# A change to a kernel

A Trainium2 kernel in Tile. Each change is traced through the code before it is run; then its result is given, and at the end why.

## The inputs

From the reference program:

~~~python
D_MODEL = 1024
BATCH = 1
SEQ = 1024
DEPTH = 2
N_A = DEPTH // 2
N_B = DEPTH - N_A
N_META = 16
A_EXPAND = 128
A_HEADS = D_MODEL // A_EXPAND
A_DV = D_MODEL // A_HEADS
A_CHUNK = 64
B_HEADS = 16
B_HDIM = D_MODEL // B_HEADS
Q_BLOCK = 128
FG_BIAS_INIT = 2.0
D_FF = ((8 * D_MODEL // 3 + 63) // 64) * 64
CONV_W = 3
EPS = 1e-6
kernel_name = "yoco_hgrn2_fox_hybrid"
_drawn_inputs = setup_inputs
def setup_inputs(seed: int = 0) -> dict:
    key = jax.random.key(seed)
    ks = jax.random.split(key, 16)
    D = D_MODEL
    def nrm(k, shape, scale):
        return jax.random.normal(k, shape, jnp.float32) * scale
    return {
        "x": nrm(ks[0], (BATCH, SEQ, D), 1.0),
        "meta_tokens": nrm(ks[1], (N_META, D), 1.0),
        "norm_gains": 1.0 + nrm(ks[2], (DEPTH, 4, D), 0.05),
        "a_w_in": nrm(ks[3], (N_A, D, 4 * D), D ** -0.5),
        "a_lb_logits": nrm(ks[4], (N_A + 1, D), 0.1),
        "a_head_norm": 1.0 + nrm(ks[5], (N_A, D), 0.05),
        "a_w_out": nrm(ks[6], (N_A, D, D), D ** -0.5),
        "kv_norm": 1.0 + nrm(ks[7], (D,), 0.05),
        "kv_w": nrm(ks[8], (D, 2 * D + B_HEADS), D ** -0.5),
        "fg_b": FG_BIAS_INIT + nrm(ks[9], (B_HEADS,), 0.1),
        "b_w_q": nrm(ks[10], (N_B, D, D), D ** -0.5),
        "b_w_out": nrm(ks[11], (N_B, D, D), D ** -0.5),
        "ffn_w_up": nrm(ks[12], (DEPTH, D, 2 * D_FF), D ** -0.5),
        "ffn_conv": nrm(ks[13], (DEPTH, CONV_W, 2 * D_FF), CONV_W ** -0.5),
        "ffn_w_down": nrm(ks[14], (DEPTH, D_FF, D), D_FF ** -0.5),
    }
def setup_inputs(seed=0):
    import zlib
    import numpy as np
    out = dict(_drawn_inputs(seed))
    spreads = {}
    factors = {}
    for name, (base, spread) in spreads.items():
        noise = np.random.default_rng([zlib.crc32(name.encode()), seed]).standard_normal(out[name].shape)
        drawn = base * np.exp(spread * noise) if base else spread * noise
        out[name] = __import__('jax').numpy.asarray(drawn.astype(out[name].dtype))
    for name, factor in factors.items():
        out[name] = (out[name] * factor).astype(out[name].dtype)
    return out
~~~

## The kernel

This version passes the check below. Lines that stand in the diff are not repeated here, as marked.

~~~python
from contextlib import ExitStack
import concourse.bass as bass
import concourse.tile as tile
from concourse import mybir
from concourse.masks import make_identity
from concourse._compat import with_exitstack
F32 = mybir.dt.float32
F32R = mybir.dt.float32r
BF16 = mybir.dt.bfloat16
I8 = mybir.dt.int8
U32 = mybir.dt.uint32
AF = mybir.ActivationFunctionType
ALU = mybir.AluOpType
AX = mybir.AxisListType
PSUM = bass.MemoryType.PSUM
P = 128
D = 1024
KT = D // P
NMETA = 16
SEQ = 1024
T = NMETA + SEQ
HEADS = 8
CH = 64
NPAIR = SEQ // (2 * CH)
DFF = 2752
FT = (DFF + P - 1) // P
EPS = 1e-6
BLK_A = [(0, 348), (348, 346), (694, 346)]
BLK_B = [(14, 342), (356, 342), (698, 342)]
# ... lines 30 to 38 stand in the diff
    nc = tc.nc
    A, V, G, PE = nc.scalar, nc.vector, nc.gpsimd, nc.tensor
    cst = ctx.enter_context(tc.tile_pool(name="cst", bufs=1))
    ar = ctx.enter_context(tc.tile_pool(name="ar", bufs=1))
    sm = ctx.enter_context(tc.tile_pool(name="sm", bufs=1))
    ps = ctx.enter_context(tc.tile_pool(name="ps", bufs=1, space=PSUM))
    cnt = [0]
    def nm(s):
        cnt[0] += 1
        return f"{s}_{cnt[0]}"
    def unit(i, name, dt=F32):
# ... lines 50 to 63 stand in the diff
    nc.sync.dma_start(gsb, gains)
    hg = cst.tile([P, KT], F32, name="hg")
    nc.sync.dma_start(hg, head_g)
    lb2 = cst.tile([P, 2, KT], F32, name="lb2")
    nc.sync.dma_start(lb2, lbl)
    cw = cst.tile([P, 2, 2 * FT - 1, 3], F32, name="cw")
    nc.sync.dma_start(cw, convw)
    lmx = cst.tile([P, KT], F32, name="lmx")
    V.tensor_max(lmx, lb2[:, 0], lb2[:, 1])
    for j in range(2):
        V.tensor_sub(lb2[:, j], lb2[:, j], lmx)
    A.activation(lb2, lb2, AF.Exp)
    V.tensor_add(lmx, lb2[:, 0], lb2[:, 1])
    V.reciprocal(lmx, lmx)
    V.tensor_mul(lmx, lb2[:, 0], lmx)
    fa = cst.tile([P, KT], F32, name="fa")
    V.tensor_scalar(fa, lmx, -0.5, 0.5, ALU.mult, ALU.add)
    nfa = cst.tile([P, KT], F32, name="nfa")
    V.tensor_scalar(nfa, fa, -1.0, None, ALU.mult)
    fb = cst.tile([P, KT], F32, name="fb")
    V.tensor_add(fb, fa, lmx)
    def split(hi, lo, src):
        A.copy(hi, src)
        V.tensor_sub(lo, src, f(hi))
    class Weights:
        def __init__(self, raws, slots):
            self.raws, self.slots, self.r, self.s = raws, slots, 0, 0
        def load(self, parts, name):
            raw = unit(self.raws[self.r % len(self.raws)], "raw")
            self.r += 1
            a, b = self.slots[self.s % len(self.slots)]
# ... lines 95 to 102 stand in the diff
            r3 = lambda raw: raw[:, :D].rearrange("p (k c) -> p k c", c=P)
            raw, wh, wl = self.load(
                lambda raw: [(r3(raw)[:, :, i * n:(i + 1) * n], w[:, c0:c0 + n].rearrange("(k p) c -> p k c", p=P))
                             for i, c0 in enumerate(c0s)], name)
            if gain is not None:
                G.tensor_mul(r3(raw), r3(raw), gain.unsqueeze(2).to_broadcast([P, KT, P]))
            with tc.high_priority(offset=OFF):
                split(wh[:, :D], wl[:, :D], raw[:, :D])
            return lambda kt: (wh[:, kt * P:(kt + 1) * P], wl[:, kt * P:(kt + 1) * P])
        def rows(self, w, r0, n=P, name="w"):
            raw, wh, wl = self.load(lambda raw: [(raw[:n, :D], w[r0:r0 + n, :])], name)
            with tc.high_priority(offset=OFF):
                split(wh[:n, :D], wl[:n, :D], raw[:n, :D])
            return lambda ot: (wh[:n, ot * P:(ot + 1) * P], wl[:n, ot * P:(ot + 1) * P])
    def mm3(pt, pairs, sl):
        n = len(pairs)
        for j, ((wh, wl), (xh, xl)) in enumerate(pairs):
            PE.matmul(pt, wh, xh[:, sl], start=(j == 0), stop=False)
            PE.matmul(pt, wh, xl[:, sl], start=False, stop=False)
            PE.matmul(pt, wl, xh[:, sl], start=False, stop=(j == n - 1))
    def proj(w, x, blocks, tag="pj"):
        for t0, n in blocks:
            pt = psum(tag)[:, :n]
            sl = slice(t0, t0 + n)
            mm3(pt, [(w(kt), x[kt]) for kt in range(KT)], sl)
# ... lines 128 to 145 stand in the diff
    def post(acc, m, sl, gpost, res, keep, pre=None):
        n = sl.stop - sl.start
        r1 = rstd_of(acc)
# ... lines 149 to 155 stand in the diff
            dst = keep(kt, sl)
            nc.sync.dma_start(dst, mk[:, n - dst.shape[-1]:])
            if pre is not None:
                split_gain(pre[1][kt], mk, pre[0], kt, sl)
                acc = sumsq(acc, mk)
        if pre is not None:
            rstd_of(acc, pre[2][:, sl])
    def split_gain(x, src, g, kt, sl):
        xh, xl = x[0][:, sl], x[1][:, sl]
        if g is None:
            return split(xh, xl, src)
        g = gsb[:, g, kt:kt + 1]
        A.mul(xh, src, g)
        V.scalar_tensor_tensor(xl, src, g, f(xh), ALU.mult, ALU.subtract)
    def dump(us, sl=slice(0, T)):
        dv = dbg.rearrange("(k p) t -> p k t", p=P)
        for kt in range(KT):
# ... lines 173 to 192 stand in the diff
    V.memset(smask[:, NMETA:T].rearrange("p (c t) -> p c t", t=CH)[:, :, 0:1], 0.0)
    cmask = cst.tile([P, 4, P], I8, name="cmask")
    G.memset(cmask, 1)
    G.affine_select(cmask, cmask, pattern=[[0, 4], [1, P]], compare_op=ALU.is_ge, fill=0, base=0, channel_multiplier=-1)
    V.memset(cmask[0:CH, :, CH:P], 0)
    at = unit(44, "at")
    G.memset(at, 0.0)
    ssb = cst.tile([P, NPAIR + 1], F32, name="ssb")
    V.memset(ssb, 1.0)
    o_u = [None] * HEADS
    t3 = lambda u: u[:, :D].rearrange("p (j v) -> p j v", v=P)
    pr = lambda j: slice(NMETA + j * P, NMETA + (j + 1) * P)
    def head(h):
        s_u = unit(33, "s")
        lf = unit(34, "lf")
        b_u = unit(35, "b")
# ... lines 209 to 224 stand in the diff
        V.tensor_scalar(s_u, s_u, nfa[:, hs], fa[:, hs], ALU.mult, ALU.add)
        V.tensor_tensor_scan(b_u, smask, lf, 0.0, ALU.mult, ALU.add)
        V.tensor_sub(d_u[:, :NMETA], b_u[:, NMETA - 1:NMETA].to_broadcast([P, NMETA]), b_u[:, :NMETA])
        dv = d_u[:, NMETA:].rearrange("p (c t) -> p c t", t=CH)
        bv = b_u[:, NMETA:].rearrange("p (c t) -> p c t", t=CH)
        V.tensor_sub(dv, bv[:, :, CH - 1:CH].to_broadcast([P, 2 * NPAIR, CH]), bv)
        eb = lf
        A.activation(eb, b_u, AF.Exp)
        A.activation(b_u, b_u, AF.Exp, scale=-1.0)
        A.activation(d_u, d_u, AF.Exp)
        for pt, sl in proj(W.cols(w_in, [2 * D + h * P]), hn, BLK_A):
            V.tensor_mul(vT[:, sl], pt, r0[:, sl])
        V.tensor_mul(b_u, b_u, s_u)
        V.tensor_mul(d_u, d_u, s_u)
        ki, ko = b_u, d_u
# ... lines 240 to 246 stand in the diff
            PE.transpose(pm[:NMETA, :P], src[:, :NMETA], ident)
            A.copy(mt[:, j], pm[:NMETA, :P])
            for b4 in range(2):
                pt = psum("g")
                for j4 in range(4):
                    PE.transpose(pt[:, j4 * P:(j4 + 1) * P], src[:, pr(4 * b4 + j4)], ident)
                A.copy(dst[:, 4 * b4:4 * b4 + 4].rearrange("p j v -> p (j v)"), pt)
        decay = sm.tile([P, 2 * NPAIR + 1], F32, tag="decay", name=nm("decay"))
        V.tensor_copy(decay[:, 0:1], eb[:, NMETA - 1:NMETA])
        V.tensor_copy(decay[:, 1:], eb[:, NMETA:].rearrange("p (c t) -> p c t", t=CH)[:, :, CH - 1])
        pm = psum("g")
        PE.matmul(pm[:NMETA, :NMETA], ki[:, :NMETA], qi[:, :NMETA], start=True, stop=True)
        V.memset(am, 0.0)
        V.copy_predicated(am, cmask[:NMETA, 0, :NMETA], pm[:NMETA, :NMETA])
        for b4 in range(2):
            pt = psum("g")
            for j4 in range(4):
                s = pr(4 * b4 + j4)
                PE.matmul(pt[:, j4 * P:(j4 + 1) * P], ki[:, s], qi[:, s], start=True, stop=True)
            V.copy_predicated(at[:, 512 * b4:512 * b4 + 512], cmask.rearrange("p j c -> p (j c)"), pt)
        atv = t3(at)
        pm = psum("g")
        PE.matmul(pm[:, :P], mt[:, 1], mt[:, 0], start=True, stop=True)
# ... lines 270 to 276 stand in the diff
            if q4 == 0:
                pd = [psum("pd") for _ in range(2)]
                po = psum("po")
            oc = slice(q4 * P, (q4 + 1) * P)
            for c in range(2):
                if 2 * j + c < 15:
                    cs = slice(c * CH, (c + 1) * CH)
                    PE.matmul(pd[c][:, oc], kt_[cs, j], vt[cs, j], start=True, stop=True)
            PE.matmul(po[:, oc], atv[:, j], vt[:, j], start=True, stop=False)
            for c in range(2):
                n = 2 * j + c
                tk = slice(NMETA + n * CH, NMETA + (n + 1) * CH)
                PE.matmul(po[c * CH:(c + 1) * CH, oc], qi[:, tk], S[:, n % 8], start=False, stop=True)
                if n < 15:
                    V.scalar_tensor_tensor(S[:, (n + 1) % 8], S[:, n % 8], decay[:, n + 1:n + 2], pd[c][:, oc],
                                           ALU.mult, ALU.add)
# ... lines 293 to 299 stand in the diff
        A.activation(sq[:NMETA, 0], om, AF.Square)
        V.tensor_reduce(ss[:NMETA, NPAIR:], sq[:NMETA, 0], AX.X, ALU.add)
        A.activation(ss, ss, AF.Sqrt, scale=1.0 / P, bias=eps)
        V.reciprocal(ss, ss)
        V.tensor_mul(on, on, ss[:, :NPAIR].unsqueeze(2).to_broadcast([P, NPAIR, P]))
        V.tensor_scalar(om, om, ss[:NMETA, NPAIR:], None, ALU.mult)
        o_u[h] = unit(16 + h, f"o{h}")
        def out(pt, sl):
            V.scalar_tensor_tensor(o_u[h][:, sl], pt, hg[:, hs], sg[:, sl], ALU.mult, ALU.mult)
        pm = psum("g")
        PE.transpose(pm[:, :NMETA], om, ident[:NMETA, :NMETA])
        out(pm[:, :NMETA], slice(0, NMETA))
        for b4 in range(2):
            pt = psum("g")
            for j4 in range(4):
                PE.transpose(pt[:, j4 * P:(j4 + 1) * P], on[:, 4 * b4 + j4], ident)
            out(pt, slice(NMETA + 512 * b4, NMETA + 512 * b4 + 512))
    V.tensor_scalar(hg, hg, 0.5, None, ALU.mult)
    for h in range(HEADS):
        head(h)
    if stage == 1:
        return dump(o_u)
    def mixer_out(o, w, blocks, WW, oh, ol, mix, done):
        ou = [None] * KT
        def part(kts):
            ws = {}
            for kt in kts:
                ou[kt] = (unit(oh[kt], f"oh{kt}", F32R), unit(ol[kt], f"ol{kt}", F32R))
                a, b = blocks[0][0], blocks[-1][0] + blocks[-1][1]
                split(ou[kt][0][:, a:b], ou[kt][1][:, a:b], o(kt)[:, a:b])
                ws[kt] = WW.rows(w, kt * P)
            return ws
        ws = part(range(4))
        mx = [None] * KT
        for ot in range(KT):
            mx[ot] = unit(mix[ot], f"mix{ot}")
            for t0, n in blocks:
                pt, sl = psum("pj")[:, :n], slice(t0, t0 + n)
                mm3(pt, [(ws[kt](ot), ou[kt]) for kt in range(4)], sl)
                A.copy(mx[ot][:, sl], pt)
        ws = part(range(4, 8))
        for t0, n in blocks:
            sl = slice(t0, t0 + n)
            acc = None
            for ot in range(KT):
                pt = psum("pj")[:, :n]
                mm3(pt, [(ws[kt](ot), ou[kt]) for kt in range(4, 8)], sl)
                with tc.high_priority(offset=OFF):
                    V.tensor_add(mx[ot][:, sl], mx[ot][:, sl], pt)
# ... lines 349 to 356 stand in the diff
            XU[kt] = (unit(XS[2 * kt], f"xh{kt}", F32R), unit(XS[2 * kt + 1], f"xl{kt}", F32R))
        return XU[kt]
# ... lines 359 to 372 stand in the diff
    def ffn(l, blocks, x, r, WW, hid, accu, done):
# ... lines 374 to 381 stand in the diff
            else:
                G.tensor_copy(u[:, :2], last)
            A.activation(y, u[:, 2:], AF.Copy, scale=cw[:, l, j, 2:3])
            V.scalar_tensor_tensor(y, u[:, 1:n + 1], cw[:, l, j, 1:2], y, ALU.mult, ALU.add)
            V.scalar_tensor_tensor(y, u[:, :n], cw[:, l, j, 0:1], y, ALU.mult, ALU.add)
            nh = sm.tile([P, 2], F32, tag="halo", name=nm("halo"), bufs=12)
            G.tensor_copy(nh, u[:, n:])
            return y, nh
        def tile_up(j):
            c0, m = HID[j]
            hh, hl = (unit(i, f"h{j}", F32R) for i in hid[count["hid"] % len(hid)])
            count["hid"] += 1
            ws = [WW.cols(w_up[l], [c0]), WW.cols(w_up[l], [DFF + c0])] if m == P else [WW.cols(w_up[l], [c0, DFF + c0])]
            halo = [None, None]
            def block(t0, n):
                sl, y = slice(t0, t0 + n), []
                for i, w in enumerate(ws):
                    pt = psum("pj")[:, :n]
                    mm3(pt, [(w(kt), x[kt]) for kt in range(KT)], sl)
                    with tc.high_priority(offset=OFF):
# ... lines 402 to 408 stand in the diff
                V.tensor_mul(yv, yv, yg)
                split(hh[:m, sl], hl[:m, sl], yv)
            return (hh[:m], hl[:m]), block
        count = {"hid": 0}
        for ci, ch in enumerate(CHUNKS):
            if ci == 0:
                ups = [tile_up(j) for j in ch]
                for t0, n in blocks:
                    for _, block in ups:
                        block(t0, n)
                hs = [h_ for h_, _ in ups]
            else:
                hs = []
                for j in ch:
                    h_, block = tile_up(j)
                    for t0, n in blocks:
                        block(t0, n)
                    hs.append(h_)
            ws = [WW.rows(w_dn[l], *HID[j]) for j in ch]
            last = ci == len(CHUNKS) - 1
            for t0, n in blocks if last else [(None, None)]:
                acc = None
                for ot in range(KT):
                    if ci == 0:
                        acc_u[ot] = unit(accu[ot], f"acc{ot}")
                    for b0, bn in ([(t0, n)] if last else blocks):
                        sl = slice(b0, b0 + bn)
                        pt = psum("g")[:, :bn]
                        mm3(pt, [(w(ot), h_) for w, h_ in zip(ws, hs)], sl)
                        with tc.high_priority(offset=OFF):
                            if ci == 0:
                                A.copy(acc_u[ot][:, sl], pt)
                            else:
                                V.tensor_add(acc_u[ot][:, sl], acc_u[ot][:, sl], pt)
                            if last:
                                acc = sumsq(acc, acc_u[ot][:, sl])
                if last:
# ... lines 446 to 460 stand in the diff
    y = x2 = [xunits(kt) for kt in range(KT)]
    QT, NQ = 114, 9
    identb = cst.tile([P, QT], BF16, name="identb")
# ... lines 464 to 481 stand in the diff
                PE.matmul(pt[:64], wf[:, kt], y[kt][j][:, sl], start=(kt + j == 0), stop=(kt + j == KT))
# ... lines 483 to 499 stand in the diff
        return slots[(count[key] - 1) % len(slots)]
    def pieces(w):
# ... lines 502 to 525 stand in the diff
                for j in range(2):
# ... lines 527 to 551 stand in the diff
            for i in range(3):
                q0 = g0 + i * QT
                kn = q0 + QT
                L = unit(rot("p", PU), "L")
                c4 = sm.tile([P, 8], F32, tag="c4", name=nm("c4"), bufs=4)[:QT]
                pad = min(T, -(-kn // P) * P)
                if pad > kn:
                    G.memset(L[:QT, kn:pad], 0.0)
                pcs = pieces(kn)
                for x, (a, b) in enumerate(pcs):
                    pt = psum("pd")[:QT, :b - a]
                    lastp = x == len(pcs) - 1
                    PE.matmul(pt, q[0][:, q0:q0 + QT], k[:, a:b], start=True, stop=False)
# ... lines 565 to 582 stand in the diff
                for i in range(f0, 3):
                    PE.transpose(pt[:kw, i * QT:(i + 1) * QT], pu[i][0][:QT, kt * P:kt * P + kw], ident[:QT, :QT])
                ps_ = ts = slice(f0 * QT, gn)
                A.copy(th[:kw, ts], pt[:kw, ps_])
                V.tensor_sub(tl[:kw, ts], pt[:kw, ps_], f(th[:kw, ts]))
                vk = v[:, kt] if kw == P else tail
# ... lines 589 to 595 stand in the diff
    for hp in range(KT):
        heads(hp)
# ... lines 598 to 625 stand in the diff
    import numpy as np
    a = {k: np.asarray(v) for k, v in inputs.items()}
    feat = lambda x: np.ascontiguousarray(x.reshape(-1, KT, P).transpose(2, 0, 1))
    w = {}
    w["hT"] = np.ascontiguousarray(np.concatenate([a["meta_tokens"], a["x"][0]], 0).T)
    w["gains"] = feat(np.concatenate([a["norm_gains"].reshape(8, D), a["kv_norm"][None]], 0))
    w["lbl"] = feat(a["a_lb_logits"])
    w["w_in"] = a["a_w_in"][0]
    w["head_g"] = feat(a["a_head_norm"])[:, 0]
    w["w_oa"] = a["a_w_out"][0]
    w["kv_w"] = a["kv_w"]
    w["fg_b"] = a["fg_b"].reshape(BH, 1)
    w["w_q"] = a["b_w_q"][0]
    w["w_ob"] = a["b_w_out"][0]
    w["w_up"] = a["ffn_w_up"]
    cw, nf = a["ffn_conv"], (FT - 1) * P
    full = lambda c: c[..., :nf].reshape(2, 3, FT - 1, P)
    half = np.concatenate([cw[..., nf:DFF], cw[..., DFF + nf:]], -1)[:, :, None]
    cw = np.concatenate([full(cw[..., :DFF]), half, full(cw[..., DFF:])], 2)
    w["convw"] = np.ascontiguousarray(cw.transpose(3, 0, 2, 1))
    w["w_dn"] = a["ffn_w_down"]
    return {f"in_{k}_dram": np.ascontiguousarray(v) for k, v in w.items()}
def kernel(**inputs):
    import numpy as np
    import concourse.bacc as _bacc
    from concourse.bass_utils import run_bass_kernel_spmd as _run
    nc = _bacc.Bacc("TRN2", target_bir_lowering=False, num_devices=1)
    arrays = layout(inputs)
    args = [nc.dram_tensor(n, a.shape, mybir.dt.from_np(a.dtype), kind="ExternalInput").ap() for n, a in arrays.items()]
    args.append(nc.dram_tensor("out_0_dram", [D, SEQ], F32, kind="ExternalOutput").ap())
    with tile.TileContext(nc) as tc:
        tile_yoco(tc, *args)
    r = _run(nc, [arrays], core_ids=[0])
    return np.ascontiguousarray(r.results[0]["out_0_dram"].T)[None]
~~~

## The check

Each version is built for the chip and then run in the instruction-level simulator with its race detector on. The run must end, and the outputs must be finite and agree with the reference within bounds. A version can fail by a data race, a semaphore race, a deadlock, NaN or inf, wrong values, a read of memory that it has not written, or a refusal by the build. The simulator fills memory that was never written with NaN and refuses most reads of bytes that still belong to an earlier tile. Tile gives a tile its slot at its first write; tiles of one tag take their slots in the order in which the code first writes them, while other ready work may be reordered; a deadlock over slots is found when the kernel is built.

## Change 1, to the kernel above

~~~diff
--- before.py
+++ after.py
@@ -30,9 +30,11 @@
 BH = 16
 HD = 64
 HID = [(j * P, P) for j in range(DFF // P)] + [(DFF // P * P, DFF % P)]
-CHUNKS = [[0, 1, 2], [3, 4, FT - 1], *[[j, j + 1, j + 2] for j in range(5, 17, 3)], [17, 18, 19, 20]]
+CHUNKS = [[0, 1, FT - 1], [2, 3, 4], *[[j, j + 1, j + 2] for j in range(5, 17, 3)], [17, 18, 19, 20]]
 OFF = 1000
-PSB = {"pj": 3, "g": 2, "pd": 2, "po": 1}
+QR = 116
+SMB = {"u": 2, "y": 3, "sq": 2, "acc": 2, "rstd": 1, "res": 2}
+PSB = {"pj": 2, "g": 3, "pd": 2, "po": 1}
 @with_exitstack
 def tile_yoco(ctx: ExitStack, tc: tile.TileContext, hT, gains, lbl, w_in, head_g, w_oa,
               kv_w, fg_b, w_q, w_ob, w_up, convw, w_dn, out, dbg=None, stage=99):
@@ -50,14 +52,16 @@
         return ar.tile([P, T], dt, tag=f"u{i}", name=nm(name))
     def psum(tag):
         return ps.tile([P, 512], F32, tag=tag, name=nm(tag), bufs=PSB[tag])
-    def tmp(n, name="t"):
-        return sm.tile([P, 350], F32, tag="t", name=nm(name), bufs=6)[:, :n]
+    def tmp(tag, n, dt=F32):
+        return sm.tile([P, 350], dt, tag=tag, name=nm(tag), bufs=SMB[tag])[:, :n]
     def f(ap):
         return ap.bitcast(F32)
     ident = cst.tile([P, P], F32, name="ident")
     make_identity(nc, ident)
     ones = cst.tile([P, P], F32, name="ones")
     V.memset(ones, 1.0 / D)
+    one1 = cst.tile([P, P], F32, name="one1")
+    V.memset(one1, 1.0)
     eps = cst.tile([P, 1], F32, name="eps")
     V.memset(eps, EPS)
     gsb = cst.tile([P, 9, KT], F32, name="gsb")
@@ -95,8 +99,9 @@
             self.s += 1
             wh = unit(a, name + "h", F32R)
             wl = unit(b, name + "l", F32R)
-            for dst, src in parts(raw):
-                nc.sync.dma_start(dst, src)
+            with tc.high_priority(offset=OFF):
+                for dst, src in parts(raw):
+                    nc.sync.dma_start(dst, src)
             return raw, wh, wl
         def cols(self, w, c0s, gain=None, name="w"):
             n = P // len(c0s)
@@ -128,18 +133,30 @@
             yield pt, sl
     def rstd_of(acc, r=None):
         n = acc.shape[-1]
-        pt = psum("g")[:, :n]
-        PE.matmul(pt, ones, acc, start=True, stop=True)
-        r = tmp(n, "rstd") if r is None else r
-        A.activation(r, pt, AF.Sqrt, bias=eps)
-        V.reciprocal(r, r)
-        return r
+        cs = [slice(c, min(c + QR, n)) for c in range(0, n, QR)]
+        pt = psum("g")
+        for j, c in enumerate(cs):
+            PE.matmul(pt[:c.stop - c.start, j:j + 1], acc[:, c], ones[:, :1], start=True, stop=True)
+        q = sm.tile([P, 4], F32, tag="rq", name=nm("rq"), bufs=2)
+        m = cs[-1].stop - cs[-1].start
+        for rows, j in ((m, slice(0, len(cs))),) if m == QR else ((QR, slice(0, 2)), (m, slice(2, 3))):
+            A.activation(q[:rows, j], pt[:rows, j], AF.Sqrt, bias=eps[:rows])
+            V.reciprocal(q[:rows, j], q[:rows, j])
+        dg = tmp("rstd", n)
+        pr = psum("g")[:, :n]
+        for j, c in enumerate(cs):
+            m = c.stop - c.start
+            V.tensor_scalar(dg[:m, c], ident[:m, :m], q[:m, j:j + 1], None, ALU.mult)
+            PE.matmul(pr[:, c], one1[:m], dg[:m, c], start=True, stop=True)
+        if r is None:
+            return pr
+        A.copy(r, pr)
     def sumsq(acc, src):
         if acc is None:
-            acc = tmp(src.shape[-1], "acc")
+            acc = tmp("acc", src.shape[-1])
             A.activation(acc, src, AF.Square)
         else:
-            sq = tmp(src.shape[-1], "sq")
+            sq = tmp("sq", src.shape[-1])
             A.activation(sq, src, AF.Square)
             G.tensor_add(acc, acc, sq)
         return acc
@@ -149,7 +166,7 @@
         acc = None
         for kt in range(KT):
             mk = m[kt][:, sl]
-            rs = sm.tile([P, 348], F32, tag="res", name=nm("res"), bufs=3)[:, :n]
+            rs = tmp("res", n)
             nc.sync.dma_start(rs, res[kt][:, sl])
             V.scalar_tensor_tensor(mk, mk, gsb[:, gpost, kt:kt + 1], r1, ALU.mult, ALU.mult)
             V.tensor_add(mk, mk, rs)
@@ -173,20 +190,22 @@
             nc.sync.dma_start(dv[:, kt, sl], us[kt][:, sl])
     h_dram = [nc.dram_tensor(f"h{j}", [KT, P, T], F32, kind="Internal").ap() for j in range(3)]
     o_dram = nc.dram_tensor("ob", [KT, P, T], F32, kind="Internal").ap()
-    c_dram = nc.dram_tensor("cneg", [BH, T], F32, kind="Internal").ap()
+    c_dram = nc.dram_tensor("csum", [BH, T], F32, kind="Internal").ap()
     hn = [(unit(kt, f"hnh{kt}", F32R), unit(8 + kt, f"hnl{kt}", F32R)) for kt in range(KT)]
     x0 = [unit(16 + kt, f"x{kt}") for kt in range(KT)]
-    r0 = unit(47, "r0")
+    r0 = unit(45, "r0")
     hTv = hT.rearrange("(k p) t -> k p t", p=P)
+    W = Weights([30, 31], [(24, 25), (26, 27), (28, 29)])
+    w0 = W.cols(w_in, [D])
     for t0, n in BLK_A:
         sl = slice(t0, t0 + n)
-        acc = None
         for kt in range(KT):
             nc.sync.dma_start(x0[kt][:, sl], hTv[kt][:, sl])
             split_gain(hn[kt], x0[kt][:, sl], 0, kt, sl)
+        acc = None
+        for kt in range(KT):
             acc = sumsq(acc, x0[kt][:, sl])
         rstd_of(acc, r0[:, sl])
-    W = Weights([30, 31], [(24, 25), (26, 27), (28, 29)])
     smask = unit(32, "smask", BF16)
     V.memset(smask, 1.0)
     V.memset(smask[:, 0:1], 0.0)
@@ -209,16 +228,16 @@
         d_u = unit(36, "d")
         vT = unit(37, "vT")
         sg = unit(38 + h % 2, "sg")
-        qi = unit(40 + h % 2, "qi")
-        vt, kt_, S = (t3(unit(i, n)) for i, n in ((42, "vt"), (43, "kt"), (46, "S")))
+        qi = unit(40, "qi")
+        vt, kt_, S = (t3(unit(i, n)) for i, n in ((42, "vt"), (43, "kt"), (41, "S")))
         on = kt_
         hs = slice(h, h + 1)
-        for pt, sl in proj(W.cols(w_in, [D + h * P]), hn, BLK_A):
+        for pt, sl in proj(W.cols(w_in, [D + h * P]) if h else w0, hn, BLK_A):
             V.tensor_mul(s_u[:, sl], pt, r0[:, sl])
             A.activation(s_u[:, sl], s_u[:, sl], AF.Tanh, scale=0.5)
         for pt, sl in proj(W.cols(w_in, [3 * D + h * P]), hn, BLK_A):
             V.tensor_mul(sg[:, sl], pt, r0[:, sl])
-            th = tmp(sl.stop - sl.start, "th")
+            th = tmp("y", sl.stop - sl.start)
             A.activation(th, sg[:, sl], AF.Tanh, scale=0.5)
             V.scalar_tensor_tensor(sg[:, sl], th, 1.0, sg[:, sl], ALU.add, ALU.mult)
         A.activation(lf, s_u, AF.Ln, scale=fa[:, hs], bias=fb[:, hs])
@@ -240,7 +259,7 @@
         for pt, sl in proj(W.cols(w_in, [h * P]), hn, BLK_A):
             V.tensor_mul(qi[:, sl], pt, eb[:, sl])
             G.tensor_mul(qi[:, sl], qi[:, sl], r0[:, sl])
-        mt = tmp(2 * P, "mt")[:NMETA].rearrange("p (j v) -> p j v", v=P)
+        mt = tmp("u", 2 * P)[:NMETA].rearrange("p (j v) -> p j v", v=P)
         am = sm.tile([NMETA, NMETA], F32, tag="am", name=nm("am"))
         for src, dst, j in ((vT, vt, 0), (ko, kt_, 1)):
             pm = psum("g")
@@ -270,7 +289,7 @@
         V.tensor_copy(S[:, 0], pm[:, :P])
         pm = psum("g")
         PE.matmul(pm[:NMETA, :P], am, mt[:, 0], start=True, stop=True)
-        om = tmp(P, "om")[:NMETA]
+        om = tmp("u", P)[:NMETA]
         A.copy(om, pm[:NMETA, :P])
         for j in range(NPAIR):
             q4 = j % 4
@@ -293,7 +312,7 @@
             if q4 == 3:
                 A.copy(on[:, j - 3:j + 1].rearrange("p j v -> p (j v)"), po)
         ss = sm.tile([P, NPAIR + 1], F32, tag="ss", name=nm("ss"))
-        sq = t3(unit(46, "sq"))
+        sq = t3(unit(41, "sq"))
         A.activation(sq, on, AF.Square)
         V.memset(ss, 1.0)
         V.tensor_reduce(ss[:, :NPAIR], sq, AX.X, ALU.add)
@@ -349,8 +368,8 @@
                     acc = sumsq(acc, mx[ot][:, sl])
             done(acc, mx, sl)
         return mx
-    W = Weights([30, 31], [(24, 25), (26, 27), (28, 29), (38, 40), (37, 44), (42, 43), (46, 47), (39, 41)])
-    XS = [0, 1, 2, 3, 8, 9, 10, 11, 20, 21, 22, 23, 38, 40, 24, 25]
+    W = Weights([30, 31], [(24, 25), (26, 27), (28, 29), (38, 32), (37, 41), (42, 43), (39, 44), (24, 25)])
+    XS = [0, 1, 2, 3, 8, 9, 10, 11, 20, 21, 22, 23, 26, 27, 28, 29]
     XU = {}
     def xunits(kt):
         if kt not in XU:
@@ -359,14 +378,14 @@
     class Lazy:
         def __getitem__(self, kt):
             return xunits(kt)
-    r1 = unit(32, "r1")
+    r1 = unit(40, "r1")
     keep = lambda j: lambda kt, sl: h_dram[j][kt][:, sl]
     mx = mixer_out(lambda kt: o_u[kt], w_oa, BLK_A, W, [0, 1, 2, 3, 16, 17, 18, 19], [8, 9, 10, 11, 33, 34, 35, 36],
                    [4, 5, 6, 7, 12, 13, 14, 15],
                    lambda acc, m, sl: post(acc, m, sl, 1, hTv, keep(0), (2, Lazy(), r1)))
     if stage == 2:
         for kt in range(KT):
-            t = unit(26, "dbg")
+            t = unit(30, "dbg")
             nc.sync.dma_start(t, h_dram[0][kt])
             nc.sync.dma_start(dbg.rearrange("(k p) t -> k p t", p=P)[kt], t)
         return
@@ -374,8 +393,8 @@
         acc_u = [None] * KT
         def conv(pt, j, last, sl):
             n = pt.shape[-1]
-            u = tmp(n + 2, "u")
-            y = tmp(n, "y")
+            u = tmp("u", n + 2)
+            y = tmp("y", n)
             V.tensor_mul(u[:, 2:], pt, r[:, sl])
             if last is None:
                 G.memset(u[:, :2], 0.0)
@@ -402,7 +421,7 @@
                         yi, halo[i] = conv(pt, j + i * FT, halo[i], sl)
                     y.append(yi)
                 if m < P:
-                    y.append(tmp(n, "yv"))
+                    y.append(tmp("y", n))
                     A.copy(y[1][:m], y[0][m:2 * m])
                 yg, yv = y[0][:m], y[1][:m]
                 A.activation(yg, yg, AF.Silu)
@@ -446,15 +465,15 @@
                     done(acc, acc_u, slice(t0, t0 + n))
     HIDS = [(16, 33), (17, 34), (18, 35), (19, 36)]
     ACCS = [4, 5, 6, 7, 12, 13, 14, 15]
-    W = Weights([30, 31], [(26, 27), (28, 29), (37, 44), (42, 43), (46, 47), (39, 41)])
+    W = Weights([30, 31, 45], [(38, 32), (37, 41), (42, 43), (39, 44), (24, 25)])
     x1 = [xunits(kt) for kt in range(KT)]
     XU = {}
-    r2 = unit(32, "r2")
+    r2 = unit(40, "r2")
     ffn(0, BLK_A, x1, r1, W, HIDS, ACCS,
         lambda acc, m, sl: post(acc, m, sl, 3, h_dram[0], keep(1), (None, Lazy(), r2)))
     if stage == 3:
         for kt in range(KT):
-            t = unit(26, "dbg")
+            t = unit(30, "dbg")
             nc.sync.dma_start(t, h_dram[1][kt])
             nc.sync.dma_start(dbg.rearrange("(k p) t -> k p t", p=P)[kt], t)
         return
@@ -464,18 +483,19 @@
     V.tensor_copy(identb, ident[:, :QT])
     maskb = cst.tile([P, QT], BF16, name="maskb")
     G.memset(maskb, 0.0)
-    G.affine_select(maskb, maskb, pattern=[[-1, QT]], compare_op=ALU.is_ge, fill=-1e30, base=0, channel_multiplier=1)
+    G.affine_select(maskb, maskb, pattern=[[-1, QT]], compare_op=ALU.is_ge, fill=1e30, base=0, channel_multiplier=1)
     fgb = cst.tile([BH, 1], F32, name="fgb")
     nc.sync.dma_start(fgb, fg_b)
-    wf = unit(13, "wfg", F32R)[:, :KT * 64].rearrange("p (k c) -> p k c", c=64)
+    wf = unit(45, "wfg", F32R)[:, :KT * 64].rearrange("p (k c) -> p k c", c=64)
     V.memset(wf.bitcast(U32), 0)
-    wr = tmp(KT * BH, "wr").rearrange("p (k c) -> p k c", c=BH)
+    wr = tmp("u", KT * BH).rearrange("p (k c) -> p k c", c=BH)
     nc.sync.dma_start(wr, kv_w[:, 2 * D:].rearrange("(k p) c -> p k c", p=P))
     V.tensor_mul(wr, wr, gsb[:, 8].unsqueeze(2).to_broadcast([P, KT, BH]))
     A.copy(wf[:, :, :BH], wr)
     V.tensor_sub(wf[:, :, 32:32 + BH], wr, f(wf[:, :, :BH]))
-    z, za, zc = unit(6, "z")[:BH], unit(7, "za")[:BH], unit(12, "zc")[:BH]
-    for t0, n in BLK_A:
+    z, za, zc = unit(38, "z")[:BH], unit(32, "za")[:BH], unit(19, "zc")[:BH]
+    def zf(i):
+        t0, n = BLK_A[i]
         pt, sl = psum("pj")[:, :n], slice(t0, t0 + n)
         for kt in range(KT):
             for j in range(2):
@@ -483,17 +503,19 @@
         A.copy(za[:, sl], pt[32:32 + BH])
         V.tensor_add(z[:, sl], za[:, sl], pt[:BH])
         V.tensor_mul(z[:, sl], z[:, sl], r2[:BH, sl])
-    A.activation(za, z, AF.Abs, bias=fgb)
-    A.activation(za, za, AF.Exp, scale=-1.0)
-    A.activation(za, za, AF.Ln, bias=1.0)
-    V.tensor_scalar(z, z, fgb, 0.0, ALU.add, ALU.min)
-    V.tensor_sub(za, za, z)
-    V.memset(z, 1.0)
-    V.tensor_tensor_scan(zc, z, za, 0.0, ALU.mult, ALU.add)
-    nc.sync.dma_start(c_dram, zc)
-    W = Weights([30, 31], [(26, 27), (28, 29), (37, 44)])
-    KS, QS, VS = [42, 43, 46], [(39, 41), (18, 16)], [19, 33, 34, 35]
-    PU, PTS = [6, 7, 12, 13, 14], [15, 47, 17]
+    def forget():
+        A.activation(za, z, AF.Abs, bias=fgb)
+        A.activation(za, za, AF.Exp, scale=-1.0)
+        A.activation(za, za, AF.Ln, bias=1.0)
+        V.tensor_scalar(z, z, fgb, 0.0, ALU.add, ALU.min)
+        V.tensor_sub(za, z, za)
+        V.memset(z, 1.0)
+        V.tensor_tensor_scan(zc, z, za, 0.0, ALU.mult, ALU.add)
+        nc.sync.dma_start(c_dram, zc)
+    W = Weights([30, 31], [(37, 41), (42, 43), (39, 44), (14, 15)])
+    KS, QS, VS = [24, 25, 6], [(33, 34), (35, 36)], [17, 18, 4, 5]
+    PU = [13, 14, 15, 19, 38]
+    pTh, pTl = unit(32, "pTh", F32R), unit(45, "pTl", F32R)
     count = {"p": 0, "pt": 0}
     def rot(key, slots):
         count[key] += 1
@@ -502,24 +524,32 @@
         k = -(-w // 512)
         b = [2 * round(w * j / k / 2) for j in range(k)] + [w]
         return list(zip(b[:-1], b[1:]))
-    def heads(hp):
-        ks = [unit(KS[(2 * hp + j) % 3], f"ks{j}", F32R) for j in range(2)]
-        lo, hi = slice(0, HD), slice(HD, P)
-        for pt, sl in proj(W.cols(kv_w, [hp * P], gsb[:, 8]), y, BLK_A):
-            k32 = tmp(sl.stop - sl.start, "k32")
-            V.tensor_mul(k32, pt, r2[:, sl])
-            for j, (a, b) in enumerate(((lo, hi), (hi, lo))):
-                A.copy(ks[j][a, sl], k32[a])
-                V.tensor_sub(ks[j][b, sl], k32[a], f(ks[j][a, sl]))
-        vT = unit(36, "vT")
-        for pt, sl in proj(W.cols(kv_w, [D + hp * P], gsb[:, 8]), y, BLK_A):
-            V.tensor_mul(vT[:, sl], pt, r2[:, sl])
+    lo, hi = slice(0, HD), slice(HD, P)
+    def load_w(which, hp):
+        return W.cols(*{"k": (kv_w, [hp * P], gsb[:, 8]), "v": (kv_w, [D + hp * P], gsb[:, 8]),
+                        "q": (w_q, [hp * P], gsb[:, 4])}[which])
+    def k_part(hp):
+        w, ks = load_w("k", hp), [unit(KS[(2 * hp + j) % 3], f"ks{j}", F32R) for j in range(2)]
+        def block(i):
+            for pt, sl in proj(w, y, BLK_A[i:i + 1]):
+                k32 = tmp("y", sl.stop - sl.start)
+                with tc.high_priority(offset=OFF):
+                    V.tensor_mul(k32, pt, r2[:, sl])
+                for j, (a, b) in enumerate(((lo, hi), (hi, lo))):
+                    A.copy(ks[j][a, sl], k32[a])
+                    V.tensor_sub(ks[j][b, sl], k32[a], f(ks[j][a, sl]))
+        return ks, block
+    def v_part(hp, vu=16):
+        w, vT = load_w("v", hp), unit(vu, "vT")
         vs = [unit(VS[(2 * hp + j) % 4], f"vs{j}", F32R)[:, :D].rearrange("p (k c) -> p k c", c=P) for j in range(2)]
-        tail = sm.tile([P, 350], F32R, tag="t", name=nm("tail"), bufs=6)[:NMETA, :2 * P].rearrange(
-            "p (k c) -> p k c", c=P)
-        for k4 in range(3):
-            pt = psum("g")
-            if k4 < 2:
+        tail = tmp("res", 2 * P, F32R)[:NMETA].rearrange("p (k c) -> p k c", c=P)
+        def block(i):
+            for pt, sl in proj(w, y, BLK_A[i:i + 1]):
+                with tc.high_priority(offset=OFF):
+                    V.tensor_mul(vT[:, sl], pt, r2[:, sl])
+        def turn():
+            for k4 in range(2):
+                pt = psum("g")
                 for k in range(4):
                     PE.transpose(pt[:, k * P:(k + 1) * P], vT[:, (4 * k4 + k) * P:(4 * k4 + k + 1) * P], ident)
                 p3 = pt.rearrange("p (k c) -> p k c", c=P)
@@ -527,25 +557,53 @@
                     d = vs[j][:, 4 * k4:4 * k4 + 4]
                     A.copy(d[:, :, :HD], p3[:, :, j * HD:(j + 1) * HD])
                     V.tensor_sub(d[:, :, HD:], p3[:, :, j * HD:(j + 1) * HD], f(d[:, :, :HD]))
-            else:
-                PE.transpose(pt[:NMETA, :P], vT[:, SEQ:], ident)
-                for j in range(2):
-                    A.copy(tail[:, j, :HD], pt[:NMETA, j * HD:(j + 1) * HD])
-                    V.tensor_sub(tail[:, j, HD:], pt[:NMETA, j * HD:(j + 1) * HD], f(tail[:, j, :HD]))
-        qs = [[unit(QS[j][i], f"q{j}{i}", F32R) for i in range(2)] for j in range(2)]
-        for pt, sl in proj(W.cols(w_q, [hp * P], gsb[:, 4]), y, BLK_B):
-            q32 = tmp(sl.stop - sl.start, "q32")
-            V.scalar_tensor_tensor(q32, pt, HD ** -0.5, r2[:, sl], ALU.mult, ALU.mult)
-            for j, (a, b) in enumerate(((lo, hi), (hi, lo))):
-                q1, q2 = qs[j]
-                A.copy(q1[a, sl], q32[a])
-                A.copy(q2[b, sl], q32[a])
-                V.tensor_sub(q2[a, sl], q32[a], f(q1[a, sl]))
-                V.tensor_sub(q1[b, sl], q32[a], f(q1[a, sl]))
+            pt = psum("g")[:NMETA, :P]
+            PE.transpose(pt, vT[:, SEQ:], ident)
+            p3 = pt.rearrange("p (k c) -> p k c", c=HD)
+            A.copy(tail[:, :, :HD], p3)
+            V.tensor_sub(tail[:, :, HD:], p3, f(tail[:, :, :HD]))
+        return (vs, tail), block, turn
+    def q_part(hp):
+        w, qs = load_w("q", hp), [[unit(QS[j][i], f"q{j}{i}", F32R) for i in range(2)] for j in range(2)]
+        def block(i):
+            for pt, sl in proj(w, y, BLK_B[i:i + 1]):
+                q32 = tmp("y", sl.stop - sl.start)
+                with tc.high_priority(offset=OFF):
+                    V.scalar_tensor_tensor(q32, pt, -HD ** -0.5, r2[:, sl], ALU.mult, ALU.mult)
+                for j, (a, b) in enumerate(((lo, hi), (hi, lo))):
+                    q1, q2 = qs[j]
+                    A.copy(q1[a, sl], q32[a])
+                    A.copy(q2[b, sl], q32[a])
+                    V.tensor_sub(q2[a, sl], q32[a], f(q1[a, sl]))
+                    A.copy(q1[b, sl], f(q2[a, sl]))
+        return qs, block
+    parts = {}
+    def heads(hp):
+        if hp == 0:
+            k, v, q, v1 = k_part(0), v_part(0), q_part(0), v_part(1, 38)
+            parts[1] = v1
+            for i in range(3):
+                zf(i)
+                for x in (k, v, q, v1):
+                    x[1](i)
+            forget()
+            v[2]()
+            v1[2]()
+        else:
+            k = k_part(hp)
+            v = parts[hp] if hp in parts else v_part(hp)
+            q = q_part(hp)
+            for x in (k, v, q):
+                if x is not parts.get(hp):
+                    for i in range(3):
+                        x[1](i)
+                if x is v and hp not in parts:
+                    v[2]()
+        W.slots = W.slots[:3]
         for j in range(2):
-            cn = unit(4 + j, "cn")
+            cn = unit([7, 12][j], "cn")
             nc.sync.dma_start(cn, c_dram[2 * hp + j:2 * hp + j + 1, :].to_broadcast([P, T]))
-            attend(qs[j], ks[j], vs[j], tail[:, j], cn, o_dram[hp], j)
+            attend(q[0][j], k[0][j], v[0][0][j], v[0][1][:, j], cn, o_dram[hp], j)
     def attend(q, k, v, tail, cn, o, j):
         for g0, gn in BLK_B:
             pu = []
@@ -565,18 +623,18 @@
                     PE.matmul(pt, q[1][:, q0:q0 + QT], k[:, a:b], start=False, stop=not lastp)
                     if lastp:
                         PE.matmul(pt[:, b - a - QT:], identb[:QT], maskb[:QT], start=False, stop=True)
-                    V.tensor_tensor_reduce(L[:QT, a:b], pt, cn[:QT, a:b], 1.0, -3e38 if x == 0 else c4[:, x - 1:x],
-                                           ALU.add, ALU.max, c4[:, x:x + 1])
-                V.tensor_scalar(c4[:, 4:5], c4[:, len(pcs) - 1:len(pcs)], -1.0, None, ALU.mult)
-                A.activation(L[:QT, :kn], L[:QT, :kn], AF.Exp, bias=c4[:, 4:5], accum_out=c4[:, 5:6])
+                    V.tensor_tensor_reduce(L[:QT, a:b], pt, cn[:QT, a:b], 1.0, 3e38 if x == 0 else c4[:, x - 1:x],
+                                           ALU.add, ALU.min, c4[:, x:x + 1])
+                A.activation(L[:QT, :kn], L[:QT, :kn], AF.Exp, scale=-1.0, bias=c4[:, len(pcs) - 1:len(pcs)],
+                             accum_out=c4[:, 5:6])
                 V.reciprocal(c4[:, 6:7], c4[:, 5:6])
-                V.tensor_scalar(L[:QT, :kn], L[:QT, :kn], c4[:, 6:7], None, ALU.mult)
+                G.tensor_scalar(L[:QT, :kn], L[:QT, :kn], c4[:, 6:7], None, ALU.mult)
                 pu.append((L, kn))
             nk = -(-pu[-1][1] // P)
             av = psum("po")
             for kt in range(nk):
-                pT = unit(rot("pt", PTS), "pT", F32R)
-                th, tl = pT[:, :gn], pT[:, gn:2 * gn]
+                c0 = rot("pt", [0, gn, 2 * gn])
+                th, tl = pTh[:, c0:c0 + gn], pTl[:, c0:c0 + gn]
                 kw = min(P, T - kt * P)
                 f0 = min(i for i in range(3) if kt * P < pu[i][1])
                 pt = psum("g")
@@ -589,7 +647,7 @@
                 PE.matmul(av[:, ps_], vk, th[:kw, ts], start=(kt == 0), stop=False)
                 PE.matmul(av[:, ps_], vk, tl[:kw, ts], start=False, stop=(kt == nk - 1))
             r, r2 = slice(j * HD, (j + 1) * HD), slice((1 - j) * HD, (2 - j) * HD)
-            ot = tmp(gn, "o")
+            ot = tmp("sq", gn)
             A.copy(ot[r], av[r, :gn])
             V.tensor_add(ot[r], ot[r], av[r2, :gn])
             nc.sync.dma_start(o[r, g0:g0 + gn], ot[r])
@@ -598,28 +656,28 @@
     B0 = BLK_B[0][0]
     def dump_dram(src):
         for kt in range(KT):
-            t = unit(26, "dbg")
+            t = unit(30, "dbg")
             nc.sync.dma_start(t[:, B0:], src[kt][:, B0:])
             nc.sync.dma_start(dbg.rearrange("(k p) t -> k p t", p=P)[kt][:, B0:], t[:, B0:])
     if stage == 4:
         return dump_dram(o_dram)
     def oload(kt):
-        t = unit([36, 43][kt % 2], "oin")
+        t = unit([16, 18][kt % 2], "oin")
         nc.sync.dma_start(t[:, B0:], o_dram[kt][:, B0:])
         return t
-    W = Weights([30, 31], [(26, 27), (28, 29), (37, 44), (19, 33), (39, 41), (18, 16), (26, 27), (28, 29)])
-    XS = [0, 1, 2, 3, 8, 9, 10, 11, 36, 43, 46, 47, 42, 32, 19, 33]
+    W = Weights([30, 31], [(37, 41), (42, 43), (39, 44), (25, 17), (33, 34), (35, 36), (24, 45), (19, 38)])
+    XS = [0, 1, 2, 3, 8, 9, 10, 11, 16, 18, 17, 25, 37, 41, 42, 43]
     XU = {}
-    r3 = unit(17, "r3")
+    r3 = unit(32, "r3")
     mixer_out(oload, w_ob, BLK_B, W, [0, 1, 2, 3, 4, 5, 6, 7], [8, 9, 10, 11, 12, 13, 14, 15],
-              [20, 21, 22, 23, 38, 40, 24, 25],
+              [20, 21, 22, 23, 26, 27, 28, 29],
               lambda acc, m, sl: post(acc, m, sl, 5, h_dram[1], keep(2), (6, Lazy(), r3)))
     if stage == 5:
         return dump_dram(h_dram[2])
-    W = Weights([30, 31], [(37, 44), (34, 35), (39, 41), (18, 16), (26, 27), (28, 29)])
+    W = Weights([30, 31, 40], [(39, 44), (33, 34), (35, 36), (24, 45), (19, 38)])
     x3 = [xunits(kt) for kt in range(KT)]
     outv = out.rearrange("(k p) t -> k p t", p=P)
-    ffn(1, BLK_B, x3, r3, W, [(4, 12), (5, 13), (6, 14), (7, 15)], [20, 21, 22, 23, 38, 40, 24, 25],
+    ffn(1, BLK_B, x3, r3, W, [(4, 12), (5, 13), (6, 14), (7, 15)], [20, 21, 22, 23, 26, 27, 28, 29],
         lambda acc, m, sl: post(acc, m, sl, 7, h_dram[2],
                                 lambda kt, sl: outv[kt][:, max(sl.start - NMETA, 0):sl.stop - NMETA]))
 def layout(inputs):
~~~

### Trace

1. Hunks in order.
- `CHUNKS` puts FT-1 in chunk 0. `QR`, `SMB` and `PSB` are set; tag "pj" drops from 3 to 2 buffers and "g" rises to 3.
- `tmp` gets its tag from the call. `one1` is added.
- `load` puts its DMAs under high priority.
- `rstd_of` becomes column sums, a diagonal and a broadcast matmul in two "g" tiles. `sumsq` uses tags "acc" and "sq"; `post` uses "res".
- Preamble: r0 moves to u45, W and `w0` come earlier. `head`: qi u40, S and sq u41; mt and om on "u", th on "y".
- Mixer A, FFN 0: new slots, XS, r1 and r2 on u40, third raw u45.
- Forget gate: `wf` u45, `z, za, zc` u38, u32, u19; split into `zf(i)` and `forget()`, sign flipped.
- Attention: `k_part`, `v_part`, `q_part`, interleaved for hp 0; `pTh`, `pTl` fixed; min instead of max; `G.tensor_scalar`.
- Mixer B, FFN 1: new slots.

2. `rstd_of` by hand. n=348 gives three slices of 116, so m == QR and one pass covers columns 0 to 2. n=346 gives 116, 116, 114, and n=342 gives 116, 116, 110; the else branch handles columns 0:2 on 116 rows and column 2 on m rows. `PE.matmul(pt[:c.stop - c.start, j:j + 1], acc[:, c], ones[:, :1], ...)` puts the mean square of each token on its own partition. `ident[:m, :m]` times `q[:m, j:j + 1]` is a diagonal, and `one1[:m]` as stationary operand broadcasts it to 128 partitions. Every byte read was written. Repeated start=True in one bank clears written-bits only, per the Trainium skill's PSUM page, and nothing here accumulates. Closed.

3. Does `post` with r1 left in PSUM break a rule? `V.scalar_tensor_tensor(mk, mk, gsb[...], r1, ...)` has one PSUM tensor input, which the PSUM page allows. r1 holds one of three "g" slots until kt=7; the nested `rstd_of` uses further slots whose readers need nothing later. Closed.

4. FFN counts. Chunk 0 is [0, 1, 21]: 2+2+1 = 5 column weights live together, and W has 5 slots. Hidden pairs: 4 slots, largest chunk 4. Halos: 5 old plus 5 new, against 12. y tiles: at most 2 held per block, against 3. Chunks cover 3+3+12+4 = 22 tiles. `rows` for tile 21 gives 64 rows on both operands. Closed.

5. Mixer A slots. The eighth weight reuses (24, 25), first written after part one's matmuls. XS 26 to 29 are part-one weights, and 20 to 23 are o_u[4..7], read by the second part's split before `post`. r1 takes u40 after the last qi, and r2 takes it after the last conv. Closed.

6. Space. Two units go: 2 × 4160 = 8320 bytes. Small tiles go from 6 × 1400 + 3 × 1392 = 12576 to 12 × 1400 = 16800, with 512 for `one1` and a few more for "rq". The total falls. Closed.

7. Sign of attention. q is scaled by `-HD ** -0.5`, the mask fills with +1e30, csum is the cumulative log of the gate, the reduction takes min, and Exp uses scale -1 with that min as bias. This is the old expression negated throughout. `A.copy(q1[b, sl], f(q2[a, sl]))` copies the same difference. `G.tensor_scalar` works on SBUF only. Closed.

8. Units live in hp 0. Listed by tag: y on 0-3, 8-11, 20-23, 26-29; r2 u40; wf u45; z u38; za u32; zc u19; weights (37,41), (42,43), (39,44), (14,15), four slots for four loads; ks 24, 25; vT u16; vs 17, 18 and 4, 5; q 33-36. The fourth part is `v1 = v_part(1, 38)`, so its vT is `unit(38, "vT")`. Tag u38 is also z's, and `ar` has bufs=1. Can z be released before vT's first write?

9. First writes on u38: `V.tensor_add(z[:, sl], za[:, sl], pt[:BH])` in `zf(0)`, then `V.tensor_mul(vT[:, sl], pt, r2[:, sl])` in v1's `block(0)`, in the same trip i=0. z's last reader is `V.tensor_tensor_scan(zc, z, za, ...)` in `forget()`, called after the loop. `forget()` reads all columns of z, so it needs `zf(2)`. vT therefore gets its slot only after `zf(2)`. Does anything between stall on vT?

10. Run tag "pj", 2 buffers.
- i=0: zf, k, v and q each take a slot and release it after evacuation. v1's `block(0)` fills a slot, say A, and its evacuating multiply waits for u38. A stays held.
- i=1: zf(1), k, v and q pass one after another through B. v1's `block(1)` then takes B, and its evacuation also writes vT, so B is held.
- i=2: `zf(2)` asks `psum("pj")` for a third slot, and none is free.

`proj` and `zf` first-write "pj" tiles in code order, so `zf(2)` cannot overtake v1's second tile.

11. Cycle: `zf(2)` waits for a "pj" slot, the slot for the vT multiply, the multiply for u38, u38 for z's release by `forget()`, and `forget()` for `zf(2)`. `high_priority` on the multiply cannot give it a slot. Even with more "pj" buffers vT would wait for z; with 2 the ring closes on every schedule.

12. Remaining places. `pTh` on u32 and PU's 19 and 38 are first written in `attend`, after `forget()`. `pTh` at three offsets up to 3 × 342 = 1026 fits in 1040. cn on 7, 12 follows FFN 0's accumulators. In mixer B, the printed weight slots follow released attention tiles. No second fault shows.

13. Weighing: one finding, certain and not dependent on timing. Slots are assigned when the kernel is built, so the cycle should be met there, before any value is computed. Forecast: the build reports a deadlock over u38 and the "pj" slots in `heads(0)`.

Verdict before the run: it deadlocks (chance of passing: 4 in 100).

### Result

The version was refused by the build.

~~~text
ValueError: Not enough space for pool "sm" with 17.28125 kb per partition, max_allocated=0 in MemoryType.SB. There was 16.8125 kb per partition left
  Pool allocated at kernel.py:45
  line 715, in kernel: tile_yoco(tc, *args)
~~~

## Trying a fix

The message says that pool "sm" asks 17.28125 kb, 17696 bytes, and 16.8125 kb, 17216, are left: 480 short. Padded to 32 bytes, the twelve `SMB` buffers take 12 × 1408 = 16896; am, decay, ss, halo, c4 and rq take 64 + 96 + 64 + 384 + 128 + 64 = 800. Step 6 credited two units, but u45 was unused before: u46 and u47 go, u45 comes, so 4160 bytes are freed against 4288 more in "sm" and 512 for `one1`. At least 480 bytes must return without losing a rotating buffer. `ones` holds 1/1024, so a diagonal scaled by D makes it serve the broadcast exactly, and `one1` can go. The ring of steps 8 to 11 stands behind this refusal; unit 13, free until `attend`, takes the early vT.

~~~diff
--- before.py
+++ after.py
@@ -61,6 +61,4 @@
     ones = cst.tile([P, P], F32, name="ones")
     V.memset(ones, 1.0 / D)
-    one1 = cst.tile([P, P], F32, name="one1")
-    V.memset(one1, 1.0)
     eps = cst.tile([P, 1], F32, name="eps")
     V.memset(eps, EPS)
@@ -147,6 +145,6 @@
         for j, c in enumerate(cs):
             m = c.stop - c.start
-            V.tensor_scalar(dg[:m, c], ident[:m, :m], q[:m, j:j + 1], None, ALU.mult)
-            PE.matmul(pr[:, c], one1[:m], dg[:m, c], start=True, stop=True)
+            V.tensor_scalar(dg[:m, c], ident[:m, :m], q[:m, j:j + 1], float(D), ALU.mult, ALU.mult)
+            PE.matmul(pr[:, c], ones[:m], dg[:m, c], start=True, stop=True)
         if r is None:
             return pr
@@ -581,5 +579,5 @@
     def heads(hp):
         if hp == 0:
-            k, v, q, v1 = k_part(0), v_part(0), q_part(0), v_part(1, 38)
+            k, v, q, v1 = k_part(0), v_part(0), q_part(0), v_part(1, 13)
             parts[1] = v1
             for i in range(3):
~~~

Dropping `one1` leaves 17216 + 512 = 17728 bytes for 17696, a margin of 32. Scaling by 1024 and by 1/1024 is exact, so the values stay. Unit 13 comes free after FFN 0's accumulator and is next wanted by the first L, after v1's turn, so `zf(2)` no longer waits on vT. The thin margin and slots in left-out lines remain the risks; a pass is likelier than not. Chance of passing: 77 in 100.

The patched version passed the check.

The pass confirms that the three edits together fit and build without a deadlock, and that the values hold in the simulator; no chip ran it. Deleting `one1` cures the space fault for the check and keeps the change's overlap, at the price of a margin of 32 bytes. No run tested deleting `one1` with vT left on unit 38, so the ring is not proven. Moving z off u38 was another place to mend.

## Why change 1 failed

A pool is placed whole: each tag takes its number of buffers times its largest tile, rounded up to the slot size, whatever is live at one time. The size in the message bears out the 32-byte rounding. Before the change, a single tag "t" with six buffers served every `tmp` call, and by the recount the earlier kernel fitted with only 160 bytes to spare.

The second fault, likely but not run by itself, has its own rule. A unit of `ar` has one buffer, so a tile written there needs every reader of the earlier tile to come first, and none of those readers may wait on what the new tile holds up. Before the change no vT shared a unit with z, and the gate's whole chain came before `heads`.

On a chip. The build refuses this version, so no program exists and nothing reaches a chip.

The trace in hindsight. Step 6 went wrong: "Two units go: 2 × 4160 = 8320 bytes" and "The total falls." It counted the departed tags 46 and 47 without checking for an arriving one. `r0 = unit(45, "r0")` introduces u45, a tag that no printed line of the earlier kernel uses. The step also used 1400 bytes per tile without slot rounding. Step 12's "No second fault shows" was false with it: the space fault was already there.

An addition would have shown the overflow. The units are 46 × 4160 = 191360 and the printed `cst` tiles come to 4256 with rounding. With `sm` that makes 213312, over the 212992 bytes (about 208 KiB usable) of the Trainium skill's SBUF page. The message implies 160 bytes less room than the page.

Steps 8 to 11 trace a likely cycle over u38 and "pj", but step 13 forecast it as the build's report, which was false. The space refusal arises inside `tile_yoco`, before scheduling on leaving the TileContext could find a deadlock. The patched version removes both at once, so its pass does not show that the cycle alone would have stopped the build.

To carry over. When a change renumbers slot tags and splits a shared scratch tag, list the distinct tags before and after, round each tile to its slot size, and add the pools in bytes against the limit. A unit counted as freed must be set against any tag number that newly appears.
